# A change to a kernel

A Trainium2 kernel in raw Bass. Each change is traced through the code before it is run; then its result is given, and at the end why.

## The inputs

From the reference program:

~~~python
D_MODEL = 1024
BATCH = 1
SEQ = 256
DEPTH = 2
EXPAND = 2
D_INNER = EXPAND * D_MODEL
N_MEM = 256
EPS = 1e-6
NEG = -1e30
BIG = 1e30
POOL_WINDOWS = (2, 4, 8, 16)
POOL_WIDTH = 3 * D_INNER // 8
POOL_GROUP = POOL_WIDTH // len(POOL_WINDOWS)
RET_HEADS = 4
RET_DK = 128
RET_DV = 192
RET_CHUNK = 128
ROPE_BASE = 10000.0
MEM_HEADS = 4
MEM_DH = 128
MEM_WIDTH = MEM_HEADS * MEM_DH
NSA_HEADS = 12
NSA_KV = 2
NSA_HPG = NSA_HEADS // NSA_KV
NSA_DH = 128
CMP_BLOCK = 32
CMP_STRIDE = 16
CMP_HIDDEN = 256
SLC_BLOCK = 64
SLC_TOPK = 8
WINDOW = 512
NSA_QBLOCK = 32
REL_BUCKETS = 32
REL_MAX_DIST = 128
EVEN_SPLITS = (POOL_WIDTH, RET_HEADS * RET_DK, RET_HEADS * RET_DK, RET_HEADS * RET_DV, MEM_WIDTH, D_INNER)
ODD_SPLITS = (NSA_HEADS * NSA_DH,) + (NSA_KV * NSA_DH,) * 6 + (3 * NSA_HEADS, MEM_WIDTH, D_INNER)
EVEN_COLS = sum(EVEN_SPLITS)
ODD_COLS = sum(ODD_SPLITS)
GRID_W = 64
NA_HEADS = 8
NA_HEAD_DIM = 64
NA_WIN_ROWS = 8
NA_WIN_COLS = 16
MLA_HEADS = 8
MLA_Q_RANK = 384
def setup_inputs(seed=0):
    out = dict(first_inputs(seed))
    for name, value in second_inputs(seed + 1).items():
        if name != "x":
            out[name + "_2"] = value
    return out
def setup_inputs(seed=0):
    import zlib
    import numpy as np
    out = dict(_drawn_inputs(seed))
    spreads = {}
    factors = {'mem_norm_g': 8.0,
     'od_cmp_pe': 3.039,
     'od_cmp_b1': 8.0,
     'norm_mix_2': 7.392,
     'na_rpb_2': 6.171,
     'mla_q_norm_2': 8.0,
     'mla_kv_norm_2': 8.0,
     'norm_moe_2': 3.784,
     'norm_ple_2': 178.154,
     'norm_final_2': 181.211}
    for name, (base, spread) in spreads.items():
        noise = np.random.default_rng([zlib.crc32(name.encode()), seed]).standard_normal(out[name].shape)
        drawn = base * np.exp(spread * noise) if base else spread * noise
        out[name] = __import__('jax').numpy.asarray(drawn.astype(out[name].dtype))
    for name, factor in factors.items():
        out[name] = (out[name] * factor).astype(out[name].dtype)
    return out
~~~

## The kernel

This version passes the check below. Parts that the changes do not touch are left out, as marked.

~~~python
from contextlib import ExitStack
import numpy as np
import concourse.bass as bass
from concourse import mybir
ALU = mybir.AluOpType
ACT = mybir.ActivationFunctionType
F32 = mybir.dt.float32
AX = mybir.AxisListType.X
P = 128
T = 256
TT = T // P
D = 1024
KC = D // P
EPS = 1e-6
NEG = -1e30
RING = 12
SLOT = 2048
RH, RDK, RDV = 4, 128, 192
HALFV = RDV // 2
MH = 4
NH, NKV, HPG = 12, 2, 6
CB, CS, NCMP = 32, 16, 15
BUCKETS = 32
WIN = (2, 4, 8, 16)
PAD = 16
BIASW = 384
LAYERS = 2
NAH, NAD = 8, 64
NADR, NADC = 15, 31
GRIDW = 64
MLH, MLN, MLR, MLV = 8, 64, 32, 64
QR, KVR = 384, 256
NE, CAP = 16, 32
NBIAS = 5 * NADC + GRIDW
GC_MEM, GC_EVEN, GC_ODD, GC_POOL, GC_B1, GC_L = 0, 8, 16, 24, 32, 36
GL = 29
GROWS = GC_L + LAYERS * GL
# ... lines 38 to 41 left out
    def put(name, a):
        a = np.asarray(a, np.float32).reshape(P, -1)
        at[name] = (sum(c.shape[1] for c in cols), a.shape[1])
        cols.append(a)
# ... lines 46 to 80 left out
    def __init__(self, eng, sem):
        self.eng, self.sem, self.base, self.n, self.saved = eng, sem, 0, 0, []
    def link(self, ins):
        self.n += 1
        ins.then_inc(self.sem, 1)
        self.eng.wait_ge(self.sem, self.base + self.n)
    def enter(self, i, stride):
        self.saved.append((self.base, self.n, stride))
        self.base, self.n = self.base + self.n + i * stride, 0
    def leave(self, trips):
        base, n, stride = self.saved.pop()
        assert self.n == stride, ("steps of a loop's body", self.n, stride)
        self.base, self.n = base, n + trips * stride
class Ring:
    def __init__(self):
        self.n, self.extra, self.saved = 0, 0, []
    def next(self):
        n = self.n
        self.n += 1
        return n % RING, n // RING + 1 + self.extra, n
    def enter(self, i, units):
        assert units % RING == 0
        self.saved.append((self.n, self.extra, units))
        self.extra = self.extra + i * (units // RING)
    def leave(self, trips):
        start, extra, units = self.saved.pop()
        assert self.n - start == units, ("units of a loop's body", self.n - start, units)
        self.n, self.extra = start + units * trips, extra
def attention(heads, fill, s="S", t="T", v="V"):
    fill = list(fill)
    take = lambda: [fill.pop(0)] if fill else []
    out = [(s, 0)] + take()
    for h in range(heads):
        if h + 1 < heads:
            out += [(s, h + 1)]
        out += [(t, h)] + take() + [(v, h)]
    return out + fill
def proj(name, *idx):
    return [("proj", name, i) for i in idx]
EVEN = (proj("e_xq", 0, 1) + proj("e_mk", 0, 1) + proj("e_mv", 0, 1)
        + attention(MH, proj("e_gate", 8, 9) + proj("e_rq", 0, 1) + proj("e_rk", 0))
        + proj("e_rk", 1) + proj("e_rv", 0) + [("qkT", i) for i in range(4)] + proj("e_rv", 1, 2)
        + proj("e_za", 0)
        + [("RS", 0)] + proj("e_gate", 4) + [("RS", 1), ("RO", 0)] + proj("e_gate", 5)
        + [("RS", 2), ("RT", 0), ("RO", 1)] + proj("e_gate", 6) + proj("e_za", 1)
        + [("RS", 3), ("RT", 1), ("RO", 2)] + proj("e_gate", 7, 0) + proj("e_za", 2)
        + [("RT", 2), ("RO", 3)] + proj("e_gate", 1) + proj("e_za", 3)
        + [("RT", 3)] + proj("e_gate", 2, 3) + proj("pool", 0, 1, 2, 3) + [("out", 0)])
ODD = (proj("o_xq", 0, 1) + proj("o_mk", 0, 1) + proj("o_mv", 0, 1)
       + attention(MH, proj("o_gate", 6, 7) + proj("o_kc", 0) + proj("o_vc", 0) + proj("o_ks", 0))
       + proj("o_kw", 0) + proj("o_vs", 0) + proj("o_vw", 0) + proj("o_gl", 0) + proj("o_q", 0) + [("cmp", 0)]
       + proj("o_gate", 0)
       + [("NS", 0)] + proj("o_q", 1)
       + [e for h, f in enumerate([("o_gate", 1), ("o_q", 2), ("o_gate", 2), ("o_q", 3), ("o_gate", 3), ("o_q", 4),
                                   ("o_gate", 4), ("o_q", 5), None, ("o_gate", 5), None, None])
          for e in [("NT", h)] + ([("NS", h + 1)] if h + 1 < NH else [])
          + (proj(*f) if f else []) + [("NV", h)]]
       + [("out", 1)])
LATENT_AT = 5
_NA = attention(NAH, proj("ql", 0, 1) + proj("kvl", 0) + proj("kr", 0) + proj("ga", 0, 1, 2, 3))
_ML = attention(MLH, proj("gb", 0, 1, 2, 3) + proj("ya", 0, 1, 2, 3))
LAYER = (proj("naq", 0, 1) + proj("nak", 0, 1) + proj("nav", 0, 1)
         + [(e[0], e[1]) if e[0] != "proj" else e for e in _NA[:-1]] + [("latent", 0)] + _NA[-1:]
         + [("LN", 0)] + proj("wq", 0, 1, 2, 3) + proj("wkv", 0, 1, 2, 3, 4, 5) + [("QT", i) for i in range(4)]
         + [(e[0], e[1] + NAH) if e[0] != "proj" else e for e in _ML]
         + proj("yb", 0, 1, 2, 3) + [("out", 2)])
PLE_A = [("pT", 0)] + proj("pw", 0, 1, 2, 3)
PLE_B = proj("pg", 0, 1, 2, 3)
FIRST_TASKS = [e[1:] for e in EVEN + ODD if e[0] == "proj"]
LAYER_TASKS = [e[1:] for e in LAYER + PLE_A + PLE_B if e[0] == "proj"]
PBANKS = 3
def task_at(l, name, i):
    if l is None:
        k = FIRST_TASKS.index((name, i))
        return k, k % PBANKS, k // PBANKS + 1
    k = LAYER_TASKS.index((name, i))
    b = k % PBANKS
    before = len(range(b, len(FIRST_TASKS), PBANKS))
    per = len(range(b, len(LAYER_TASKS), PBANKS))
    return k, b, before + k // PBANKS + 1 + l * per
OUT_ROWS = {0: [(1536 + 256 * i, P) for i in range(2)] + [(768 + 192 * i, HALFV) for i in range(4)]
# ... lines 162 to 164 left out
OUT_CHUNKS = {0: [16, 18, 8, 10, 12, 14, 0, 2, 4, 6], 1: [12, 14, 0, 2, 4, 6, 8, 10], 2: [0, 2, 4, 6]}
SHARE = {"pool": 4, "wq": 2, "wkv": 3, "ya": 2, "yb": 2, "pw": 2}
def units_of(entry):
    if entry[0] == "proj":
        name, i = entry[1:]
        n = SHARE.get(name, 1)
        return [(name, i // n)] if i % n == 0 else []
    if entry[0] == "out":
        return [("out", entry[1], i) for i in range(len(OUT_ROWS[entry[1]]))]
    if entry[0] == "cmp":
        return [("cmp1", i) for i in range(8)] + [("cmp2", 0)]
    return []
FIRST_UNITS = [u for e in EVEN + ODD for u in units_of(e)]
LAYER_UNITS = [u for e in LAYER for u in units_of(e)]
MOE_UNITS = 12
PLE_UNITS = [u for e in PLE_A + PLE_B for u in units_of(e)]
PER_LAYER = len(LAYER_UNITS) + NE * MOE_UNITS + len(PLE_UNITS)
def build(nc, a, out, at):
    ctx = ExitStack()
    with ctx:
        def sem(name):
            return ctx.enter_context(nc.semaphore(name))
        ring = ctx.enter_context(nc.sbuf_tensor("ring", [P, RING * SLOT], F32))
        WORDS = 28500
        big = ctx.enter_context(nc.sbuf_tensor("big", [P, WORDS], F32))
        banks = [ctx.enter_context(nc.psum_tensor(f"bank{i}", [P, 512], F32)) for i in range(8)]
        scratch = nc.dram_tensor("bias_rows", [NH, 512], F32, kind="Internal").ap()
        bias_tiles = nc.dram_tensor("bias_tiles", [P, NH, BIASW], F32, kind="Internal").ap()
        rpb_rows = nc.dram_tensor("rpb_rows", [LAYERS, P, NAH, NBIAS], F32, kind="Internal").ap()
        top = [0]
        def take(words):
            top[0] += words
            assert top[0] <= WORDS, top[0]
            return top[0] - words
        def view(off, rows, *dims, start=0):
            n = int(np.prod(dims))
            v = big[start:start + rows, off:off + n]
            if len(dims) == 1:
                return v
            names = "abcd"[:len(dims)]
            return v.rearrange(f"p ({' '.join(names)}) -> p {' '.join(names)}",
                               **{c: d for c, d in zip(names, dims)})
        def strided(off, rows, *dims):
            return bass.AP(big, off, [[WORDS, rows]] + [list(d) for d in dims])
# ... lines 209 to 214 left out
        def con(name):
            o, n = at[name]
            return big[:, con_at + o:con_at + o + n]
# ... lines 218 to 230 left out
        G = view(G_at, P, 20, T)
# ... lines 232 to 240 left out
        xq_at = take(3072)
        e_xq, e_mk, e_mv = (view(xq_at + 1024 * i, P, *d) for i, d in enumerate([(4, T), (4, T), (TT, 512)]))
        pooled = view(xq_at, HALFV, 8, T)
        rr_at = take(2048)
# ... lines 245 to 257 left out
        qT = view(qT_at, P, NH, T)
        o_xq, o_mk, o_mv = (view(qT_at + 1024 * i, P, *d) for i, d in enumerate([(4, T), (4, T), (TT, 512)]))
        ksw = view(take(2 * NKV * T), P, 2, NKV, T)
        vsw_at = G_at + 16 * T
# ... lines 262 to 264 left out
        S_W = 528
# ... lines 266 to 278 left out
        na_at = take(3072)
        naq, nak, nav = (view(na_at + 1024 * i, P, *d) for i, d in enumerate([(4, T), (4, T), (TT, 512)]))
        mlT = view(na_at, P, 4, T)
        B_at = take(4096)
        B = view(B_at, P, NAH, TT, T)
        KT, QT = view(B_at, MLN + MLR, MLH, T), view(B_at + 2048, MLN + MLR, MLH, T)
        F_at = take(NAH * NBIAS)
        Fb = view(F_at, P, NAH, NBIAS)
        Q = view(F_at, P, TT, MLH, MLN + MLR)
# ... lines 288 to 326 left out
        sc_done, negmax, exp_done, recip_done = sem("scores_done"), sem("negmax"), sem("exp_done"), sem("recip_done")
        probs_ready, pT_psum, pT_ready, pv_done, pv_read = (
            sem(n) for n in ("probs_ready", "pT_psum", "pT_ready", "pv_done", "pv_read"))
        n_sc, n_read, n_max, n_exp, n_fac, n_probs, n_tp, n_pT, n_pv, n_y = (
            sem("nsa_" + n) for n in ("scores", "scores_read", "max", "exp", "factor", "probs", "pT_psum", "pT", "pv", "y"))
        qkT_psum, qkT_ready = sem("qkT_psum"), sem("qkT_ready")
# ... lines 333 to 353 left out
        def done(eng, ins, s, n):
            ins.then_inc(s, 1)
            eng.wait_ge(s, n)
        waited = sem("waited")
        def stand(eng):
            eng.sem_inc(waited, 1)
        N1, N2 = len(FIRST_TASKS), len(LAYER_TASKS)
        def done_count(l, k):
            return k + 1 if l is None else N1 + k + 1 + l * N2
        def wait_done(eng, l, name, i):
            eng.wait_ge(proj_done, done_count(l, task_at(l, name, i)[0]))
        def wait_evicted(eng, l, name, i):
            _, b, n = task_at(l, name, i)
            eng.wait_ge(evict[b], n)
        def bank_of(l, name, i):
            return banks[task_at(l, name, i)[1]]
        def inc_evicted(ins, l, name, i):
            return ins.then_inc(evict[task_at(l, name, i)[1]], 1)
        def att_at(l, h):
            return h if l is None else 2 * MH + h + l * (NAH + MLH)
        def norm_at(l, j):
            return j if l is None else 4 + j + 3 * l
        def normT_at(l, j):
            return j if l is None else 3 + j + 3 * l
        def out_at(l, j):
            return j if l is None else 2 + l
        def wait_norm_src(eng, l, j):
# ... lines 381 to 390 left out
            if l is not None:
                eng.wait_ge(gl_ready, l + 1 if l is not LAYERS else LAYERS)
        G_OF = {"e_gate": lambda i: (HALFV, 2 * i) if i < 8 else (P, 16 + 2 * (i - 8)),
                "o_gate": lambda i: (P, 2 * i)}
        GATES = [t for t in FIRST_TASKS if t[0] in G_OF]
        block = ctx.enter_context(nc.Block())
        @block.sync
        def _(sp):
# ... lines 399 to 405 left out
            def slot_view(s, rows, *dims):
                v = ring[0:rows, s * SLOT:s * SLOT + int(np.prod(dims))]
                return v.rearrange("p (a b) -> p a b", a=dims[0]) if len(dims) == 2 else \
                    v.rearrange("p (a b c) -> p a b c", a=dims[0], b=dims[1])
            def load(src, rows, *dims):
                s, rnd, n = w.next()
                if n >= RING:
                    sp.wait_ge(begun, n - RING + 2 + (rnd - n // RING - 1) * RING)
                sp.dma_start(slot_view(s, rows, *dims), src).then_inc(units_in[s], 16)
            def tall(m, c0, n):
                load(m[:, c0:c0 + n].rearrange("(k p) c -> p k c", p=P), P, KC, n)
            def wide(m, r0, rows):
                load(m[r0:r0 + 2 * rows, :].rearrange("(k p) c -> p k c", p=rows), rows, 2, D)
# ... lines 419 to 447 left out
            def flat(m, *lead):
                return m.rearrange("l e d f -> (l e d) f") if len(m.shape) == 4 else m.rearrange("l d f -> (l d) f")
            def rows_of(m, l, n, r0, rows, c0, cols):
                return flat(m)[bass.ds(l * n + r0, rows), c0:c0 + cols]
            def tall_l(m, l, n, c0, cols, r0=0, rows=None):
                rows = rows or n
                load(rows_of(m, l, n, r0, rows, c0, cols).rearrange("(k p) c -> p k c", p=P), P, rows // P, cols)
            with sp.Fori(0, LAYERS) as l:
                w.enter(l, PER_LAYER)
                for unit in LAYER_UNITS:
# ... lines 458 to 466 left out
                    elif name == "wkv":
                        tall_l(a["mla_wkv_up_2"], l, KVR, 512 * i, 512)
                    elif name in ("ya", "yb"):
                        tall_l(a["w_na_o_2"] if name == "ya" else a["w_mla_o_2"], l, 512, 512 * i, 512)
                    else:
                        tall_l(a["w_out_2"], l, D, 0, D, OUT_ROWS[2][unit[2]][0], 256)
# ... lines 473 to 496 left out
        def _(pe):
            mm = nc.tensor.matmul
            w = Ring()
            class Unit:
                def __init__(s):
                    s.slot, rnd, _ = w.next()
                    pe.wait_ge(units_in[s.slot], 16 * rnd)
                    s.first = True
                def at(s, rows, *dims):
                    v = ring[0:rows, s.slot * SLOT:s.slot * SLOT + int(np.prod(dims))]
                    return v.rearrange("p (a b) -> p a b", a=dims[0])
                def mark(s, ins):
                    if s.first:
                        ins.then_inc(begun, 1)
                        s.first = False
                    return ins
            unit = [None]
            def tr(dst, src):
                rows = src.shape[0]
                return nc.tensor.transpose(dst, src, ident[0:rows, 0:rows])
            def norm_T(l, j):
                pe.wait_ge(u_ready, 2 * (normT_at(l, j) + 1))
                for b in range(4):
                    for k in range(2 * b, 2 * b + 2):
                        for t in range(TT):
                            ins = tr(banks[4 + b][:, (k % 2) * T + t * P:(k % 2) * T + (t + 1) * P],
                                     u[:, t, k * P:(k + 1) * P])
                    ins.then_inc(uT_psum, 1)
            def wait_uT(l, j):
                pe.wait_ge(uT_ready, 6 * (normT_at(l, j) + 1))
            def feat(bank, wv, width, src, k_n, chunks=2):
                for c in range(chunks):
                    for k in range(k_n):
                        ins = unit[0].mark(mm(bank[0:width, c * T:(c + 1) * T], wv[:, k, c * width:(c + 1) * width],
                                              src[:, k, :], start=k == 0, stop=k == k_n - 1))
                return ins
            def tok(bank, wv, n, src, k_n, c0=0):
                for t in range(TT):
                    for k in range(k_n):
                        ins = unit[0].mark(mm(bank[:, t * T:t * T + n], src[:, k, t * P:(t + 1) * P],
                                              wv[:, k, c0:c0 + n], start=k == 0, stop=k == k_n - 1))
                return ins
            def project(l, name, i):
                k, b, n = task_at(l, name, i)
                if i % SHARE.get(name, 1) == 0:
                    unit[0] = Unit()
                if not isinstance(n, int) or n > 1:
                    pe.wait_ge(evict[b], n - 1)
                bank, U = banks[b], unit[0]
                if name in ("e_mk", "o_mk"):
                    ins = feat(bank, U.at(P, KC, 256), P, memT, KC)
                elif name in ("e_mv", "o_mv"):
                    ins = tok(bank, U.at(P, KC, 256), 256, memT, KC)
                elif name == "e_za" or (name == "e_gate" and i < 8):
                    ins = feat(bank, U.at(P, KC, 2 * HALFV), HALFV, uT, KC)
                elif name in ("e_rq", "e_rk", "e_rv", "o_vs", "o_vw", "nav", "kvl"):
# ... lines 553 to 568 left out
                elif name == "wkv":
# ... lines 570 to 576 left out
                    else:
                        for t in range(TT):
                            for kk in range(2):
                                vals = wv[:, kk, :].rearrange("p (h s) -> p h s", h=4)[:, :, MLN:MLN + MLV]
                                ins = mm(bank[:, t * T:(t + 1) * T].rearrange("p (h s) -> p h s", h=4),
                                         lnkv[:, kk, t * P:(t + 1) * P], vals, start=kk == 0, stop=kk == 1)
                elif name in ("ya", "yb"):
                    src = naT if name == "ya" else mlT
                    if name == "ya" and i == 0:
                        pe.wait_ge(pv_read, att_at(l, NAH - 1) + 1)
                    if name == "yb" and i == 0:
                        pe.wait_ge(pv_read, att_at(l, NAH + MLH - 1) + 1)
                    ins = feat(bank, U.at(P, 4, 512)[:, :, (i % 2) * 256:(i % 2 + 1) * 256], P, src, 4)
                elif name == "pw":
# ... lines 591 to 598 left out
            def scores(l, h, i, kind):
                bank = banks[3 + h % 2]
                if not isinstance(i, int) or i >= 2:
                    pe.wait_ge(exp_done, 2 * (i - 1))
                if kind == "e" and h == 0:
# ... lines 604 to 625 left out
                ins.then_inc(sc_done, 1)
            def probs_T(h, i, src):
                pe.wait_ge(probs_ready, i + 1)
                if not isinstance(i, int) or i >= 2:
                    pe.wait_ge(pT_ready, i - 1)
                for kt in range(TT):
                    for t in range(TT):
                        ins = tr(banks[5 + h % 2][:, kt * T + t * P:kt * T + (t + 1) * P],
                                 src[:, h % 2, t, kt * P:(kt + 1) * P])
                ins.then_inc(pT_psum, 1)
            def values(l, h, i, kind):
                pe.wait_ge(pT_ready, i + 1)
                if not isinstance(i, int) or i >= 2:
                    pe.wait_ge(pv_read, i - 1)
                n, p0 = P, 0
                for kt in range(TT):
                    if kind in "eo":
                        v = (e_mv if kind == "e" else o_mv)[:, kt, h * P:(h + 1) * P]
                        pt = (e_pT if kind == "e" else o_pT)[:, h % 2, kt, :]
                    else:
                        n, p0 = NAD, NAD * (h % 2)
                        hh = h % NAH
                        v = (nav if kind == "na" else mlv)[:, kt, hh * NAD:(hh + 1) * NAD]
                        pt = b_pT[:, h % 2, kt, :]
                    ins = mm(banks[7][p0:p0 + n, (h % 2) * T:(h % 2 + 1) * T], v, pt, start=kt == 0, stop=kt == TT - 1)
                ins.then_inc(pv_done, 1)
            def out_proj(l, j):
                for b in range(PBANKS):
                    tasks = (FIRST_TASKS if l is None else LAYER_TASKS)
                    last = {0: ("pool", 3), 1: ("o_gate", 5), 2: ("yb", 3)}[j]
                    k = tasks.index(last)
                    name, i = tasks[k - (k - b) % PBANKS]
# ... lines 658 to 660 left out
                if j == 1:
                    pe.wait_ge(pv_read, 2 * MH)
                if j == 2:
                    pe.wait_ge(exp_done, 2 * att_at(l, NAH + MLH))
                    pe.wait_ge(merged, 4 * (l + 1))
                src = G
                n = len(OUT_ROWS[j])
                for i, (_, rows) in enumerate(OUT_ROWS[j]):
                    U = Unit()
                    if j == 1 and i >= 2:
                        pe.wait_ge(n_y, 2 * (i - 2) + 2)
                    wv = U.at(rows, 2, D)
                    for kk in range(2):
# ... lines 674 to 690 left out
            for j, plan in enumerate((EVEN, ODD)):
                kind = "eo"[j]
                P_, _ = (e_P, e_pT) if j == 0 else (o_P, o_pT)
# ... lines 694 to 696 left out
                for entry in plan:
# ... lines 698 to 729 left out
                    elif what == "RO":
                        pe.wait_ge(r_att, h + 1)
                        if h == 0:
                            pe.wait_ge(pv_read, MH)
                            for c in range(3):
                                wait_evicted(pe, None, "e_rv", c)
# ... lines 736 to 753 left out
                    elif what == "cmp":
                        pe.wait_ge(exp_done, 4 * MH)
                        pe.wait_ge(pT_ready, 2 * MH)
                        pe.wait_ge(pv_read, 2 * MH)
                        for kv in range(2):
                            pe.wait_ge(c_x, kv + 1)
                            for part in range(4):
                                U = Unit()
# ... lines 762 to 769 left out
                        U = Unit()
# ... lines 771 to 779 left out
                    elif what == "NS":
# ... lines 781 to 785 left out
                        if h % 2 == 0:
                            wait_evicted(pe, None, "o_q", h // 2)
                        if h >= 1:
                            pe.wait_ge(n_read, h)
# ... lines 790 to 797 left out
                        ins.then_inc(n_sc, 1)
                    elif what == "NT":
                        pe.wait_ge(n_probs, h + 1)
                        if h >= 1:
# ... lines 802 to 804 left out
                                ins = tr(banks[5][:, br * T + t * P:br * T + (t + 1) * P], strided(
                                    sx_at + (h % 2) * 2 * S_W + t * S_W + br * T, P, (1, P)))
                        ins.then_inc(n_tp, 1)
                        for br in range(2):
                            tr(banks[6][:, br * P:(br + 1) * P], strided(
                                sx_at + (h % 2) * 2 * S_W + S_W + br * T + P, P, (1, P)))
                        for t in range(TT):
                            ins = tr(banks[6][0:NCMP, T + t * P:T + (t + 1) * P], strided(
                                sx_at + (h % 2) * 2 * S_W + t * S_W + 2 * T, P, (1, NCMP)))
                        ins.then_inc(n_tp, 1)
                    elif what == "NV":
                        pe.wait_ge(n_pT, 3 * (h + 1))
                        if h >= 2:
                            pe.wait_ge(n_y, h - 1)
                        g = h // HPG
                        dst = banks[7][:, (h % 2) * T:(h % 2 + 1) * T]
                        pa = npT[h % 2]
                        mm(dst, vcmp[:, g, :], view(pa + 768, NCMP, T), start=True, stop=False)
                        for br in range(2):
                            mm(dst, vsw[:, br, 0, g * P:(g + 1) * P], view(pa + br * T, P, T), start=False, stop=False)
                        for br in range(2):
                            ins = mm(dst[:, P:T], vsw[:, br, 1, g * P:(g + 1) * P], view(pa + 512 + br * P, P, P),
                                     start=False, stop=br == 1)
                        ins.then_inc(n_pv, 1)
                    elif what == "out":
                        out_proj(None, j)
            with pe.Fori(0, LAYERS) as l:
# ... lines 832 to 896 left out
                with pe.Fori(0, NE) as e:
# ... lines 898 to 909 left out
                    for up in range(2):
                        for part in range(4):
                            U = Unit()
# ... lines 913 to 926 left out
                    for half in range(2):
                        for fb in range(2):
                            U = Unit()
# ... lines 930 to 954 left out
        def _(act):
            A = nc.scalar.activation
# ... lines 957 to 961 left out
            def rows(name, r0, n, off, w=P):
                src = bass.AP(a[name].tensor, off, [[w, n], [1, w]])
                act.dma_start(grow[r0:r0 + n, 0:w], src).then_inc(rows_in, 16)
# ... lines 965 to 986 left out
            def norm_in(l, j, src):
                wait_norm_src(act, l, j)
                A(u[:, 0, :], src[:, 0, :], ACT.Square, accum_out=ss[:, 0:1]).then_inc(norm_ss, 1)
                act.wait_ge(norm_rstd, norm_at(l, j) + 1)
                A(u[:, 0, :], src[:, 0, :], ACT.Copy, scale=rstd[:, 0:1]).then_inc(u_ready, 1)
            def norm_out(l, j, dst, gains):
                for b in (2, 3):
                    act.wait_ge(uT_psum, 4 * normT_at(l, j) + b + 1)
                    for k in (2 * b, 2 * b + 1):
                        A(dst[:, k, :], banks[4 + b][:, (k % 2) * T:(k % 2 + 1) * T], ACT.Copy,
                          scale=gains[:, k:k + 1]).then_inc(uT_ready, 1)
            def copy(dst, src, s):
                return A(dst, src, ACT.Copy).then_inc(s, 1)
            COPY = {
# ... lines 1001 to 1008 left out
                "o_vs": lambda i, b: (vsw[:, 0], b), "o_vw": lambda i, b: (vsw[:, 1], b),
                "o_q": lambda i, b: (qT[:, 2 * i:2 * i + 2, :], b),
                "naq": lambda i, b: (naq[:, 2 * i:2 * i + 2, :], b), "nak": lambda i, b: (nak[:, 2 * i:2 * i + 2, :], b),
                "nav": lambda i, b: (nav[:, :, 256 * i:256 * i + 256], b),
# ... lines 1013 to 1016 left out
            TANH = {"o_gl": lambda i, b: (gts, b[:, :, 0:3 * NH]),
                    "ga": lambda i, b: (G[:, 2 * i:2 * i + 2, :], b),
                    "gb": lambda i, b: (G[:, 8 + 2 * i:10 + 2 * i, :], b)}
            def evacuate(l, name, i):
                bank = bank_of(l, name, i)
                b = bank[:, :].rearrange("p (t c) -> p t c", t=2)
                if name in G_OF:
                    gi = GATES.index((name, i))
                    r = G_OF[name](i)[0]
                    wait_done(act, l, name, i)
                    if gi >= 2:
                        wait_evicted(act, l, *GATES[gi - 2])
                    A(th[0:r, gi % 2], b[0:r], ACT.Tanh, scale=0.5).then_inc(tanh_ready, 1)
                elif name in COPY:
                    wait_done(act, l, name, i)
                    if name == "e_za":
                        act.wait_ge(rows_clear, 3)
                        if i:
                            act.wait_ge(pooled_ready, i)
                    dst, src = COPY[name](i, b)
                    inc_evicted(A(dst, src, ACT.Copy), l, name, i)
                elif name in TANH:
                    wait_done(act, l, name, i)
                    dst, src = TANH[name](i, b)
                    inc_evicted(A(dst, src, ACT.Tanh, scale=0.5), l, name, i)
                elif name == "wq":
                    wait_done(act, l, name, i)
                    dst = Q[:, i % 2, 4 * (i // 2):4 * (i // 2) + 4, :]
                    inc_evicted(A(dst, bank[:, 0:384].rearrange("p (h c) -> p h c", h=4), ACT.Copy), l, name, i)
                elif name == "wkv":
                    wait_done(act, l, name, i)
                    if i % 3 < 2:
                        h0 = 4 * (i // 3) + 2 * (i % 3)
                        ins = A(KT[0:MLN, h0:h0 + 2, :], b[0:MLN], ACT.Copy)
                    else:
                        ins = A(mlv[:, :, 256 * (i // 3):256 * (i // 3) + 256], b, ACT.Copy)
                    inc_evicted(ins, l, name, i)
                elif name == "pg":
                    wait_done(act, l, name, i)
                    if i >= 2:
                        act.wait_ge(x_ple, TT + 4 * l + i - 1)
                    inc_evicted(A(th[:, i % 2], b, ACT.Tanh, scale=0.5), l, name, i)
            def exps(h, i, buf, scale, from_bank):
                act.wait_ge(negmax, i + 1)
                if not isinstance(i, int) or i >= 2:
                    act.wait_ge(pT_psum, i - 1)
                for t in range(TT):
                    src = banks[3 + h % 2][:, t * T:(t + 1) * T] if from_bank else buf[:, h % 2, t, :]
                    A(buf[:, h % 2, t, :], src, ACT.Exp, bias=nbias[:, h % 2, t:t + 1], scale=scale,
                      accum_out=esum[:, h % 2, t:t + 1]).then_inc(exp_done, 1)
            def copy_pT(h, i, dst):
                act.wait_ge(pT_psum, i + 1)
                if not isinstance(i, int) or i >= 2:
                    act.wait_ge(pv_done, i - 1)
                copy(dst[:, h % 2].rearrange("p t c -> p (t c)"), banks[5 + h % 2][:, :], pT_ready)
# ... lines 1072 to 1075 left out
            for j, plan in enumerate((EVEN, ODD)):
# ... lines 1077 to 1082 left out
                for entry in plan:
# ... lines 1084 to 1105 left out
                    elif what == "NS":
                        act.wait_ge(n_max, h + 1)
                        for t in range(TT):
                            base = sx_at + (h % 2) * 2 * S_W + t * S_W
                            for br, (off, n) in enumerate(((2 * T, NCMP), (0, P * (t + 1)), (T, P * (t + 1)))):
                                s_ = view(base + off, P, n)
                                ins = A(s_, s_, ACT.Exp, bias=nnm[:, h % 2, t, br:br + 1],
                                        accum_out=nsum[:, h % 2, t, br:br + 1])
                        ins.then_inc(n_exp, 1)
                    elif what == "NT":
                        act.wait_ge(n_tp, 2 * h + 1)
                        if h >= 2:
# ... lines 1118 to 1125 left out
            with act.Fori(0, LAYERS) as l:
# ... lines 1127 to 1134 left out
                for entry in LAYER:
# ... lines 1136 to 1138 left out
                    elif what == "S":
                        na = h < NAH
                        exps(h, att_at(l, h), b_S, 1.0 if na else (MLN + MLR) ** -0.5, not na)
                    elif what == "T":
                        copy_pT(h, att_at(l, h), b_pT)
# ... lines 1144 to 1172 left out
        def _(dve):
            V = nc.vector
            steps = Steps(dve, v_step)
            def norm_stats(l, j, src):
                wait_norm_src(dve, l, j)
                V.tensor_tensor_reduce(out=u[:, 1, :], in0=src[:, 1, :], in1=src[:, 1, :], scale=1.0, scalar=0.0,
                                       op0=ALU.mult, op1=ALU.add, accum_out=ss[:, 1:2]).then_inc(norm_ss, 1)
                dve.wait_ge(norm_rstd, norm_at(l, j) + 1)
            def norm(l, j, src, dst, gains):
                norm_stats(l, j, src)
                V.tensor_scalar(u[:, 1, :], src[:, 1, :], rstd[:, 1:2], None, ALU.mult).then_inc(u_ready, 1)
                for b in (0, 1):
                    dve.wait_ge(uT_psum, 4 * normT_at(l, j) + b + 1)
                    V.tensor_tensor(dst[:, 2 * b:2 * b + 2, :], banks[4 + b][:, :].rearrange("p (k c) -> p k c", k=2),
                                    gains[:, 2 * b:2 * b + 2].unsqueeze(2).broadcast_to([P, 2, T]),
                                    ALU.mult).then_inc(uT_ready, 1)
                dve.wait_ge(uT_ready, 6 * (normT_at(l, j) + 1))
            def norm_last(l, j, g, signal):
                norm_stats(l, j, x)
                for t in range(TT):
                    V.scalar_tensor_tensor(out=x[:, t, :], in0=x[:, t, :], scalar=rstd[:, t:t + 1], in1=g,
                                           op0=ALU.mult, op1=ALU.mult).then_inc(signal, 1)
                dve.wait_ge(signal, TT)
            def rope_half(o1, o2, x1, x2, cos, sin, signal):
                t4 = [view(rp_at + 128 * n, P, *x1.shape[1:]) if int(np.prod(x1.shape[1:])) == 128 else
                      view(rp_at + 128 * n, P, int(np.prod(x1.shape[1:]))).rearrange(
                          "p (a b c) -> p a b c", a=x1.shape[1], b=x1.shape[2]) for n in range(4)]
                for dst, p, q in zip(t4, (x1, x2, x1, x2), (cos, sin, sin, cos)):
                    steps.link(V.tensor_tensor(dst, p, q, ALU.mult))
                steps.link(V.tensor_tensor(o1, t4[0], t4[1], ALU.subtract))
                V.tensor_tensor(o2, t4[2], t4[3], ALU.add).then_inc(signal, 1)
            def evacuate(l, name, i):
                evacuate_task(l, name, i)
                if name in G_OF or name in ("e_rq", "e_rk", "pool", "ya"):
                    wait_evicted(dve, l, name, i)
            def evacuate_task(l, name, i):
# ... lines 1209 to 1217 left out
                elif name in ("e_rq", "e_rk"):
# ... lines 1219 to 1224 left out
                    h4 = lambda v: v.rearrange("p t (h s) c -> p t h s c", h=2)
                    dst = rr[:, int(name == "e_rk"), :, 256 * i:256 * i + 256].rearrange(
                        "p t (h s c) -> p t h s c", h=2, s=2)
                    cc, ss_ = h4(rot[:, 0]), h4(rot[:, 1])
# ... lines 1229 to 1231 left out
                elif name == "pool":
# ... lines 1233 to 1242 left out
                    inc_evicted(ins, l, name, i)
                elif name in ("ya", "yb"):
                    wait_done(dve, l, name, i)
                    wait_evicted(dve, l, "g" + name[1], i)
# ... lines 1247 to 1254 left out
                elif name == "wq" and i == 3:
                    for c in range(4):
                        wait_evicted(dve, l, "wq", c)
                    for t in range(TT):
                        pe_ = Q[:, t, :, MLN:].rearrange("p h (s o c) -> p h s o c", s=2, o=2)
                        cs, sn = (con(n).rearrange("p (t s c) -> p t s c", t=TT, s=2)[:, t].unsqueeze(1)
                                  .broadcast_to([P, MLH, 2, 8]) for n in ("mcos", "msin"))
                        x1, x2 = pe_[:, :, :, 0, :], pe_[:, :, :, 1, :]
                        rope_half(x1, x2, x1, x2, cs, sn, qrope)
# ... lines 1264 to 1273 left out
            def smax(h, i, scale):
                dve.wait_ge(sc_done, i + 1)
                b = banks[3 + h % 2][:, :].rearrange("p (t c) -> p t c", t=TT)
                steps.link(V.tensor_reduce(nmax[:, h % 2, :], b, AX, ALU.max, negate=True))
                done(dve, V.tensor_scalar(nbias[:, h % 2, :], nmax[:, h % 2, :], scale, None, ALU.mult), negmax, i + 1)
            def recip(h, i):
                dve.wait_ge(exp_done, 2 * (i + 1))
                done(dve, V.reciprocal(rsum[:, h % 2, :], esum[:, h % 2, :]), recip_done, i + 1)
            def add_out(l, j):
                for c in range(4):
                    dve.wait_ge(wout_done, 4 * out_at(l, j) + c + 1)
                    xs = x[:, c // 2, (c % 2) * 512:(c % 2 + 1) * 512]
                    done(dve, V.scalar_tensor_tensor(out=xs, in0=banks[c][:, :], scalar=0.5, in1=xs, op0=ALU.mult,
                                                     op1=ALU.add), x_ready, 4 * out_at(l, j) + c + 1)
# ... lines 1288 to 1292 left out
            dve.wait_ge(setup_sb, 3)
            norm(None, 0, memx, memT, gT[:, GC_MEM:])
            norm(None, 1, x, uT, gT[:, GC_EVEN:])
            for j, plan in enumerate((EVEN, ODD)):
                if j == 1:
                    norm(None, 2, x, uT, gT[:, GC_ODD:])
                for entry in plan:
                    what, h = entry[0], entry[1]
                    if what == "proj":
                        evacuate(None, *entry[1:])
                    elif what == "S":
                        smax(h, h + MH * j, P ** -0.5)
                    elif what == "T":
                        recip(h, h + MH * j)
                    elif what == "V":
                        dve.wait_ge(pv_done, h + MH * j + 1)
                        wait_evicted(dve, None, *(("e_gate", 8 + h // 2) if j == 0 else ("o_gate", 6 + h // 2)))
                        g = G[:, (16 if j == 0 else 12) + h, :]
                        done(dve, V.tensor_tensor(g, banks[7][:, (h % 2) * T:(h % 2 + 1) * T], g, ALU.mult),
                             pv_read, h + MH * j + 1)
                    elif what == "RS":
                        if h == 0:
                            dve.wait_ge(decay_in, 16)
                            dve.wait_ge(qkT_psum, 4)
                        if h >= 2:
# ... lines 1318 to 1376 left out
                                in0=banks[3 + t][:, 0:2 * nk].rearrange("p (b c) -> p b c", b=2), scalar=P ** -0.5,
                                in1=strided(b0 + P - P * t, P, (0, 2), (1, nk)), op0=ALU.mult, op1=ALU.add))
                        cs_ = strided(base + 2 * T, P, (S_W, 2), (1, NCMP))
                        V.scalar_tensor_tensor(
                            out=cs_, in0=banks[3][:, T:T + 2 * NCMP].rearrange("p (b c) -> p b c", b=2),
                            scalar=P ** -0.5, in1=strided(b0 + P + CB - 1, P, (-P, 2), (CS, NCMP)),
                            op0=ALU.mult, op1=ALU.add).then_inc(n_read, 1)
                        dve.wait_ge(n_read, h + 1)
                        for t in range(TT):
                            steps.link(V.tensor_reduce(nnm[:, h % 2, t, 1:3], strided(
                                base + t * S_W, P, (T, 2), (1, P * (t + 1))), AX, ALU.max, negate=True))
                        done(dve, V.tensor_reduce(nnm[:, h % 2, :, 0], cs_, AX, ALU.max, negate=True), n_max, h + 1)
                    elif what == "NT":
                        dve.wait_ge(n_exp, h + 1)
                        steps.link(V.reciprocal(nrs[:, h % 2], nsum[:, h % 2]))
                        done(dve, V.tensor_tensor(nfac[:, h % 2], nrs[:, h % 2],
                                                  gts.rearrange("p t (b h) -> p t b h", h=NH)[:, :, :, h], ALU.mult),
                             n_fac, h + 1)
                    elif what == "NV":
                        dve.wait_ge(n_pv, h + 1)
                        wait_evicted(dve, None, "o_gate", h // 2)
                        done(dve, V.tensor_tensor(G[:, h, :], banks[7][:, (h % 2) * T:(h % 2 + 1) * T], G[:, h, :],
                                                  ALU.mult), n_y, h + 1)
                    elif what == "out":
                        add_out(None, j)
# ... lines 1402 to 1404 left out
            with dve.Fori(0, LAYERS) as l:
# ... lines 1406 to 1408 left out
                for entry in LAYER:
                    what, h = entry[0], entry[1]
                    i = att_at(l, h) if what in "STV" else None
                    if what == "proj":
                        evacuate(l, *entry[1:])
                    elif what == "S" and h < NAH:
                        dve.wait_ge(nabias, NAH * l + h + 1)
                        dve.wait_ge(sc_done, i + 1)
                        dve.wait_ge(pT_psum, i - 1)
                        s_ = b_S[:, h % 2]
                        steps.link(V.scalar_tensor_tensor(
                            out=s_.rearrange("p t c -> p (t c)"), in0=banks[3 + h % 2][:, :], scalar=NAD ** -0.5,
                            in1=B[:, h].rearrange("p t c -> p (t c)"), op0=ALU.mult, op1=ALU.add))
                        done(dve, V.tensor_reduce(nbias[:, h % 2, :], s_, AX, ALU.max, negate=True), negmax, i + 1)
                    elif what == "S":
                        smax(h, i, (MLN + MLR) ** -0.5)
                    elif what == "T":
                        recip(h, i)
                    elif what == "V":
                        dve.wait_ge(pv_done, i + 1)
                        r = slice(NAD * (h % 2), NAD * (h % 2) + NAD)
                        dst = (naT if h < NAH else mlT)[r, (h % NAH) // 2, :]
                        done(dve, V.tensor_copy(dst, banks[7][r, (h % 2) * T:(h % 2 + 1) * T]), pv_read, i + 1)
                    elif what == "latent":
                        for nm, c in (("ql", 0), ("ql", 1), ("kvl", 0), ("kr", 0)):
                            wait_evicted(dve, l, nm, c)
                        for n, (src, wd) in enumerate(((ql, QR), (kvl, KVR))):
                            for t in range(TT):
                                last = V.tensor_tensor_reduce(
# ... lines 1438 to 1448 left out
                        dve.wait_ge(lat_rstd, l + 1)
                        for n, src in enumerate((ql, kvl)):
                            for t in range(TT):
                                V.tensor_scalar(src[:, t, :], src[:, t, :], lrstd[:, 2 * n + t:2 * n + t + 1], None,
                                                ALU.mult).then_inc(lat_ready, 1)
                        dve.wait_ge(lat_ready, 4 * (l + 1))
                    elif what == "LN":
# ... lines 1456 to 1464 left out
                        V.tensor_copy(KT[MLN:MLN + MLR], banks[6][0:MLR, T:2 * T].unsqueeze(1)
                                      .broadcast_to([MLR, MLH, T])).then_inc(ln_ready, 1)
                        dve.wait_ge(ln_ready, 4 * (l + 1))
                    elif what == "out":
# ... lines 1469 to 1528 left out
        def _(pool):
# ... lines 1530 to 1536 left out
            def norm(l, j):
                pool.wait_ge(norm_ss, 2 * (norm_at(l, j) + 1))
                if l is not None:
                    stand(pool)
                steps.link(g.tensor_scalar(ms, ss, 1.0 / D, EPS, ALU.mult, ALU.add))
                g.tensor_tensor(rstd, ms, neghalf[:, 0:2], ALU.pow).then_inc(norm_rstd, 1)
            def normalise(h, i, buf):
                pool.wait_ge(recip_done, i + 1)
                g.tensor_tensor(buf[:, h % 2], buf[:, h % 2], rsum[:, h % 2, :].unsqueeze(2).broadcast_to([P, TT, T]),
                                ALU.mult).then_inc(probs_ready, 1)
            norm(None, 0)
            norm(None, 1)
            for j, plan in enumerate((EVEN, ODD)):
                if j == 1:
                    norm(None, 2)
                for entry in plan:
# ... lines 1553 to 1559 left out
                    elif entry[1:2] == ("e_za",):
# ... lines 1561 to 1572 left out
                        g.tensor_tensor(o, o, zb[0][:, :, PAD:], ALU.subtract).then_inc(pooled_ready, 1)
                    elif what == "NT":
                        pool.wait_ge(n_fac, h + 1)
                        base = sx_at + (h % 2) * 2 * S_W
# ... lines 1577 to 1584 left out
            with pool.Fori(0, LAYERS) as l:
# ... lines 1586 to 1594 left out
                for entry in LAYER:
                    what, h = entry[0], entry[1]
                    if what == "T":
                        normalise(h, att_at(l, h), b_S)
                    elif what == "latent":
                        pool.wait_ge(lat_ss, l + 1)
                        for n, wd in enumerate((QR, KVR)):
                            stand(pool)
                            steps.link(g.tensor_scalar(lms[:, 2 * n:2 * n + 2], lss[:, 2 * n:2 * n + 2], 1.0 / wd, EPS,
# ... lines 1604 to 1617 left out
STEPS_LAYER, POOL_LAYER = 67, 5
_INS = ["x", "mem", "norm_g", "final_g", "mem_norm_g", "rel_bias", "ev_w_in", "ev_pool_w", "ev_pool_scale",
# ... lines 1620 to 1623 left out
def kernel(**inputs):
# ... lines 1625 to 1629 left out
    for name, arr in [(n, inputs[n]) for n in _INS] + [("consts", consts), ("decay", decay), ("hot", hot)]:
        arr = np.ascontiguousarray(arr)
        arrays[f"in_{name}"] = arr
        args[name] = nc.dram_tensor(f"in_{name}", arr.shape, mybir.dt.from_np(arr.dtype), kind="ExternalInput").ap()
    out = nc.dram_tensor("out", (1, T, D), F32, kind="ExternalOutput").ap()
# ... lines 1635 to 1637 left out
~~~

## The check

Each version is built for the chip and then run in the instruction-level simulator with its race detector on. The run must end, and the outputs must be finite and agree with the reference within bounds. A version can fail by a data race, a semaphore race, a deadlock, NaN or inf, wrong values, a read of memory that it has not written, or a refusal by the build. The simulator fills memory that was never written with NaN and refuses most reads of bytes that still belong to an earlier tile.

## Change 1, to the kernel above

~~~diff
--- before.py
+++ after.py
@@ -129,18 +129,17 @@
 ODD = (proj("o_xq", 0, 1) + proj("o_mk", 0, 1) + proj("o_mv", 0, 1)
        + attention(MH, proj("o_gate", 6, 7) + proj("o_kc", 0) + proj("o_vc", 0) + proj("o_ks", 0))
        + proj("o_kw", 0) + proj("o_vs", 0) + proj("o_vw", 0) + proj("o_gl", 0) + proj("o_q", 0) + [("cmp", 0)]
-       + proj("o_gate", 0)
        + [("NS", 0)] + proj("o_q", 1)
-       + [e for h, f in enumerate([("o_gate", 1), ("o_q", 2), ("o_gate", 2), ("o_q", 3), ("o_gate", 3), ("o_q", 4),
-                                   ("o_gate", 4), ("o_q", 5), None, ("o_gate", 5), None, None])
+       + [e for h, f in enumerate([("o_gate", 0), ("o_q", 2), ("o_gate", 1), ("o_q", 3), ("o_gate", 2), ("o_q", 4),
+                                   ("o_gate", 3), ("o_q", 5), ("o_gate", 4), None, ("o_gate", 5), None])
           for e in [("NT", h)] + ([("NS", h + 1)] if h + 1 < NH else [])
           + (proj(*f) if f else []) + [("NV", h)]]
        + [("out", 1)])
 LATENT_AT = 5
 _NA = attention(NAH, proj("ql", 0, 1) + proj("kvl", 0) + proj("kr", 0) + proj("ga", 0, 1, 2, 3))
-_ML = attention(MLH, proj("gb", 0, 1, 2, 3) + proj("ya", 0, 1, 2, 3))
+_ML = attention(MLH, proj("gb", 1, 2, 3) + proj("ya", 0, 1, 2, 3))
 LAYER = (proj("naq", 0, 1) + proj("nak", 0, 1) + proj("nav", 0, 1)
-         + [(e[0], e[1]) if e[0] != "proj" else e for e in _NA[:-1]] + [("latent", 0)] + _NA[-1:]
+         + [(e[0], e[1]) if e[0] != "proj" else e for e in _NA[:-1]] + [("latent", 0)] + proj("gb", 0) + _NA[-1:]
          + [("LN", 0)] + proj("wq", 0, 1, 2, 3) + proj("wkv", 0, 1, 2, 3, 4, 5) + [("QT", i) for i in range(4)]
          + [(e[0], e[1] + NAH) if e[0] != "proj" else e for e in _ML]
          + proj("yb", 0, 1, 2, 3) + [("out", 2)])
@@ -1302,7 +1301,6 @@
                         evacuate(None, *entry[1:])
                     elif what == "S":
                         smax(h, h + MH * j, P ** -0.5)
-                    elif what == "T":
                         recip(h, h + MH * j)
                     elif what == "V":
                         dve.wait_ge(pv_done, h + MH * j + 1)
@@ -1386,7 +1384,6 @@
                             steps.link(V.tensor_reduce(nnm[:, h % 2, t, 1:3], strided(
                                 base + t * S_W, P, (T, 2), (1, P * (t + 1))), AX, ALU.max, negate=True))
                         done(dve, V.tensor_reduce(nnm[:, h % 2, :, 0], cs_, AX, ALU.max, negate=True), n_max, h + 1)
-                    elif what == "NT":
                         dve.wait_ge(n_exp, h + 1)
                         steps.link(V.reciprocal(nrs[:, h % 2], nsum[:, h % 2]))
                         done(dve, V.tensor_tensor(nfac[:, h % 2], nrs[:, h % 2],
@@ -1420,9 +1417,9 @@
                             out=s_.rearrange("p t c -> p (t c)"), in0=banks[3 + h % 2][:, :], scalar=NAD ** -0.5,
                             in1=B[:, h].rearrange("p t c -> p (t c)"), op0=ALU.mult, op1=ALU.add))
                         done(dve, V.tensor_reduce(nbias[:, h % 2, :], s_, AX, ALU.max, negate=True), negmax, i + 1)
+                        recip(h, i)
                     elif what == "S":
                         smax(h, i, (MLN + MLR) ** -0.5)
-                    elif what == "T":
                         recip(h, i)
                     elif what == "V":
                         dve.wait_ge(pv_done, i + 1)
~~~

### Trace

1. The hunks.
- 1a, `ODD`: the lone `proj("o_gate", 0)` before `("NS", 0)` goes. The fills become h0 gate0, h1 q2, h2 gate1, h3 q3, h4 gate2, h5 q4, h6 gate3, h7 q5, h8 gate4, h10 gate5. This touches the task order, banks 0-2, `evict[b]`, `proj_done`, `th`, `G`, `qT` and the ring unit order.
- 1b, `LAYER`: `("gb", 0)` moves between `("latent", 0)` and `("V", 7)`, and `_ML` has one fill fewer. This touches `G[:, 8:10]`, banks 0-2 and `LAYER_TASKS`.
- 2: `recip` for memory attention moves from T to S on DVE (`exp_done`, `recip_done`, `rsum`, `esum`).
- 3: the NSA reciprocal and factor move from NT to NS on DVE (`n_exp`, `n_fac`, `nrs`, `nfac`, `gts`, `v_step`).
- 4: `recip` moves from T to S for NA and MLA heads.

2. Task order in ODD. Before: o_q0, gate0, q1, gate1, q2, gate2, q3, gate3, q4, gate4, q5, gate5. After: o_q0, q1, gate0, q2, gate1, q3, gate2, q4, gate3, q5, gate4, gate5. The count is unchanged. `task_at`, `GATES` and `FIRST_UNITS` are computed from the plan, so banks and counts follow. The last task is still `("o_gate", 5)`, which is what `out_proj` names. `GATES` keeps the order 6, 7, 0..5, so `th[gi % 2]` and the wait on `GATES[gi - 2]` are as before.

3. Does each consumer still come after its producer? NV(h) on DVE has `wait_evicted(dve, None, "o_gate", h // 2)`. DVE's own `evacuate` also waits for the gate's eviction at the proj entry. Gate k now sits at h=2k, just before NV(2k): gate0 before NV0, gate3 before NV6, gate5 before NV10. NS(h) on PE waits for `o_q` h//2 at even h. q1 precedes NT0 and NS2, q2 (h1) precedes NS4 (issued in h3's group), and q5 (h7) precedes NS10. No wait names a later entry.

4. Do the gates overwrite something live? o_gate i writes `G[:, 2i:2i+2]`. Each of gates 0-5 moves later in every engine's program, so it passes at least the waits it passed before. q1..q5 keep their place against NS/NT/NV. `qT` aliases `o_xq, o_mk, o_mv`. q1 (`qT[:, 2:4]`, part of o_xq) still follows NS0 on PE and follows `cmp` with its `pe.wait_ge(pv_read, 2 * MH)`. ACT's copy waits on `wait_done`, which carries that order. Bank reuse is held by `pe.wait_ge(evict[b], n - 1)` whichever task lands in the bank.

5. LAYER. `_NA` has 8 fills: one after S0 and one after each of T0..T6. It ends T7, V7, so gb0 lands after `latent` and before V7. The list of proj tasks becomes ..., ga3, gb0, wq0-3, wkv0-5, gb1-3, ya0-3, yb0-3. The count is unchanged and the last task is still `("yb", 3)`. The `SHARE` groups stay contiguous: wq pairs, wkv triples, and ya0/ya1 and ya2/ya3 with no other proj between them, so `unit[0]` is right.

6. Is `G[:, 8:10]` free at the earlier point? ACT writes it after `wait_done(act, l, "gb", 0)`. At that point ga0-3 have written `G[:, 0:8]`. The printed views inside G are `vsw_at = G_at + 16 * T`, which is rows 16 and up and belongs to ODD. `B` and `Fb` come from their own `take`, and `naq` and `mlT` from one `take` that they share. Lines 288-326 are left out, so further aliases of G cannot be listed from the printed code. The previous layer's readers (yb evacuation, `out_proj`) end before `add_out` and the next norm, and gb0's matmul reads `uT` after that norm. The reader waits by name: `wait_evicted(dve, l, "g" + name[1], i)`. gb0's bank is one of 0-2, apart from the attention banks 3-7.

7. `_ML` fills: gb1 after S8, then gb2, gb3, ya0, ya1, ya2, ya3 after T8..T13. ya0 waits `pv_read >= att_at(l, 7) + 1`, which V7 met long before. It also waits ga0's eviction, which is earlier still. The middle of the ya evacuation is left out; the order ya0..3 then yb0..3 is unchanged.

8. Can `recip` at S deadlock? Plan order is S0, S1, T0, V0, S2, T1, V1, ... At S(i), DVE now waits `exp_done >= 2(i+1)`. ACT's `exps` at S(i) needs `negmax >= i+1`, which DVE has just given, and `pT_psum >= i-1`, the PE transpose T(i-2).
- i=0, 1 in EVEN: no `pT_psum` wait; `exp_done` reaches 2, then 4.
- i=2: needs T0. PE's T0 needs `probs_ready >= 1`, pool needs `recip_done >= 1`, and DVE gave that at S0.
- Layer 0, h=15: i=23 needs `pT_psum >= 22`, T of i=21, earlier in every program.
ACT's entries before S(i) wait only on DVE work from entries before S(i). The chain points backwards throughout. `recip_done` still rises once per head in order of i, with `done(..., i + 1)`.

9. Does the earlier write of `rsum[:, h % 2]` meet pool's read for head i-2? recip(i) follows `exp_done >= 2(i+1)`. Those exps follow `act.wait_ge(pT_psum, i - 1)`. That increment is on the last transpose of T(i-2), after `pe.wait_ge(probs_ready, i - 1)`, which is attached to `normalise(i-2)`. The chain closes it for i>=2; i=0 and 1 have no earlier reader. ACT's next write of `esum[:, h % 2]` at i+2 follows `negmax >= i+3`, issued by DVE after `done` on recip(i). `exp_done` cannot run ahead of the wait, since exps(i+1) need `negmax >= i+2`, given only after recip(i).

10. NSA, progress. Order: NS0, q1, NT0, NS1, gate0, NV0, NT1, NS2, q2, NV1, ... DVE at NS(h) waits `n_exp >= h+1`, and ACT's NS(h) needs `n_max >= h+1`, given on the line above. Before NS(h), ACT has NT(h-1), which waits `n_tp >= 2h-1`. PE gives that after `n_probs >= h`, and pool after `n_fac >= h`, given at NS(h-1). For h=1, ACT's NT0 needs `n_fac >= 1` from NS0. For h=11, NT10 needs `n_fac >= 11` from NS10. The NT waits for h>=2 on ACT and h>=1 on PE are partly left out; they belong to earlier entries, and DVE's NV(h-2) precedes NS(h). No cycle forms.

11. NSA, `nfac[:, h % 2]` against pool's read for head h-2. DVE's NS(h) previously reached this write only after NV(h-1). Now it has passed NV(h-2): `dve.wait_ge(n_pv, h - 1)`. PE's NV(h-2) follows `n_pT >= 3(h-1)` and PE's NT(h-2) with `pe.wait_ge(n_probs, h - 1)`. The line that increments `n_probs` is left out, but NT transposes pool's product, and pool's NT block is where `nfac` is consumed. For h=2 the program reads NS1, gate0, NV0, NT1, NS2, so NV0 comes first. `nrs` is DVE-only: written with `steps.link` and read under `done`.

12. The factor now first reads `gts` at NS0 instead of NT0. ACT writes it in the `o_gl` evacuation, which comes before ACT's NS0 exps, and DVE waits `n_exp >= 1`. The Trainium skill, "PSUM — Partial Sum Buffer", states that the ScalarE queue is strict FIFO and that an increment attached to an instruction fires on its completion. Between the old and new position only q1's evacuation drops out, and it has no DVE action in the printed branches and writes `qT`, not `gts`. The ordering edge is the same `n_exp` wait. `nsum` is rewritten at NS(h+2) after `n_max >= h+3`, which comes after the reciprocal's link.

13. Step counts. The moved `steps.link` is outside the `Fori` and keeps its total. `recip` uses `done`, so `STEPS_LAYER = 67` stands. `PER_LAYER` is unchanged. The DVE T and NT entries now match no branch and emit nothing.

14. Weighing. No fault is certain on any schedule, and no cycle was found. The riskiest new accesses are the earlier `rsum` write, closed by `act.wait_ge(pT_psum, i - 1)`, and the earlier `nfac` write, closed by `dve.wait_ge(n_pv, h + 1)` at NV(h-2). The remaining doubt is an unprinted alias of `G[:, 8:10]` for gb0, which would show as a race or wrong values. The forecast is a pass.

Verdict before the run: it passes the check (chance of passing: 85 in 100).

### Result

The version failed with a data race.

~~~text
PsumBankConflict: PSUM bank conflict (core 0): PE WRITE(bank7) and the earlier DVE READ(bank7) both use PSUM bank 7, partitions 0-31, and nothing orders them: the earlier instruction is DVE instruction #38 and engine PE is only synchronized with DVE instructions through #33.
Prior Instruction I-4701 : DVE TensorTensor wait:S[evicted1]>=3 out=[dt.float32@big_set+12900:[[28500, 128], [1, 256]]] in=[dt.float32@bank7_set:[[512, 128], [1, 256]], dt.float32@big_set+12900:[[28500, 128], [1, 256]]] op=AluOpType.mult  update:S[pv_read]++1
Current Instruction I-891 :  PE Matmult wait:S[pv_read]>=2 out=[dt.float32@bank7_set+256:[[512, 128], [1, 256]]] in=[dt.float32@big_set+16996:[[28500, 128], [1, 256]], dt.float32@big_set+19940:[[28500, 128], [1, 128]]] start_tensor_calc=True stop_tensor_calc=False tile_size=(128, 128) tile_position=(0, 0) 
~~~

## Trying a fix

PE's Matmult writes bank7+256, the odd half, after `pv_read>=2`: `values` with i=3. DVE's TensorTensor is V2's read of the even half of bank 7, whose increment makes `pv_read` 3. `pe.wait_ge(pv_read, i - 1)` frees only the half, while the conflict is per bank. Formerly DVE ran V2, then `recip` at T3, and `recip_done`, `probs_ready`, `pT_psum`, `pT_ready` carried that order to PE. The moved `recip(h, h + MH * j)` runs at S3, before V2. Heads 1 and 2 stay ordered because ACT copies after exps of the next head; the last head has none. NV has the same slip: the factor now precedes NV(h-1), and PE waits `n_y` at h - 1. Waiting for the previous head's read at both matmuls keeps the early reciprocals.

~~~diff
--- before.py
+++ after.py
@@ -635,6 +635,6 @@
             def values(l, h, i, kind):
                 pe.wait_ge(pT_ready, i + 1)
-                if not isinstance(i, int) or i >= 2:
-                    pe.wait_ge(pv_read, i - 1)
+                if not isinstance(i, int) or i >= 1:
+                    pe.wait_ge(pv_read, i)
                 n, p0 = P, 0
                 for kt in range(TT):
@@ -814,6 +814,6 @@
                     elif what == "NV":
                         pe.wait_ge(n_pT, 3 * (h + 1))
-                        if h >= 2:
-                            pe.wait_ge(n_y, h - 1)
+                        if h >= 1:
+                            pe.wait_ge(n_y, h)
                         g = h // HPG
                         dst = banks[7][:, (h % 2) * T:(h % 2 + 1) * T]
~~~

Each value matmul now follows DVE's read for the previous head, so neither half of bank 7 is written during a read of the other. That read needs only `pv_done` or `n_pv` of the previous head, its gate, and DVE entries whose PE work precedes this matmul, so no cycle forms. Counts and step totals stay. The remaining risk is a hidden alias of `G[:, 8:10]` or an order in left-out lines that leaned on the old `recip` place. Chance of passing: 82 in 100.

The patched version passed the check.

The run confirms that the patch cures the reported fault in the simulator; the patched version was not run on a chip. For NA and MLA heads the `values` wait adds more order than needed: `p0 = NAD * (h % 2)` puts neighbouring heads in different quadrants. In the printed plan ACT's exps of the next head, which come before its copy at T, already carry that order for every head but the last of a group, so at most the last head's value matmul loses a chance to overlap the previous head's read. The `n_y` hunk was not tested alone; its need rests partly on left-out waits.

## Why change 1 failed

The rule that decides the case comes from the Trainium skill, "PSUM — Partial Sum Buffer": two engines must be kept apart per bank × quadrant, even on disjoint columns. Before the change the order from DVE's previous V to PE's next one came from the place of `recip` at T, after that V's `done`, and not from the `pv_read` wait itself.

On a chip, if the two accesses overlap, that skill page gives `PSUM_COLLISION`, status 1004 and mostly wrong read data.

The trace in hindsight. No step visited `banks[7]` in `values`, although its lines are printed. Steps 8 and 9 tested the moved `recip` for deadlock and for `rsum` and `esum` only, and did not ask which other waits leaned on `recip_done`.

Step 8's own order, "S0, S1, T0, V0, S2, T1, V1", shows T(i) after V(i-1) and S(i) before it. Setting that beside `pe.wait_ge(pv_read, i - 1)` and the two halves `(h % 2) * T` of one bank, and running the last trip h=3, where `if h + 1 < heads` adds no S, would have shown the gap.

Step 11 noticed the same shift against NV(h-1) but followed only `nfac`. Step 14 therefore named the wrong riskiest accesses, and its "No fault is certain on any schedule" did not hold for the check, which reports a missing order. Its doubt about an alias of `G[:, 8:10]` did not show: the patched version keeps the early gb0 and passed.

To carry over. When a signalling instruction moves earlier in an engine's program, list the accesses it now precedes and check which downstream waits relied on it for them, on the last trip too. Where two buffers are halves of one PSUM bank in the same quadrant, one engine's write of one half and another engine's read of the other half must be ordered too, whichever comes first.
